# A change to a kernel

A Trainium2 kernel in raw Bass. Each change is traced through the code before it is run; then its result is given, and at the end why.

## The inputs

From the reference program:

~~~python
D_MODEL = 1024
BATCH = 1
SEQ = 512
DEPTH = 2
MEM_LEN = 256
EPS = 1e-6
POS_OFFSET_MAX = 1024
N_GROUPS_MIX = 4
GROUP_W = 256
D_MIX = N_GROUPS_MIX * GROUP_W
MLA_HEADS = 4
MLA_Q_RANK = 256
MLA_KV_RANK = 128
MLA_NOPE = 64
MLA_ROPE = 32
MLA_QK_DIM = MLA_NOPE + MLA_ROPE
MLA_V = GROUP_W // MLA_HEADS
ROPE_THETA = 10000.0
Q_BLOCK = 128
POOL_WINDOWS = (2, 4, 8, 16)
POOL_GROUP = GROUP_W // len(POOL_WINDOWS)
SWA_HEADS = 4
SWA_KV_HEADS = 2
SWA_HEAD_DIM = GROUP_W // SWA_HEADS
SWA_WINDOW = 128
CONV_W = 3
CONV_CH = GROUP_W
A_COLS = MLA_Q_RANK + MLA_KV_RANK + MLA_ROPE
B_COLS = GROUP_W
C_COLS = (SWA_HEADS + 2 * SWA_KV_HEADS) * SWA_HEAD_DIM
D_COLS = 3 * CONV_CH
IN_COLS = A_COLS + B_COLS + C_COLS + D_COLS
XA_HEADS = 4
XA_HEAD_DIM = 64
N_EXPERT_GROUPS = 4
EXPERTS_PER_GROUP = 8
N_EXPERTS = N_EXPERT_GROUPS * EXPERTS_PER_GROUP
TOP_K = 2
D_EXPERT = 256
MOE_BLOCK = 256
kernel_name = "hybrid_parallel_heads_mla_pool_swa_conv_hmoe"
~~~

The reference program's inputs, by name, type and shape:

~~~text
x: float32 [1, 512, 1024]
mem: float32 [1, 256, 1024]
positions: int32 [1, 512]
norm_mix: float32 [2, 1024]
w_in: float32 [2, 1024, 1952]
mla_g_cq: float32 [2, 256]
mla_w_uq: float32 [2, 256, 384]
mla_g_ckv: float32 [2, 128]
mla_w_ukv: float32 [2, 128, 512]
mla_g_q: float32 [2, 96]
mla_g_k: float32 [2, 96]
pool_w: float32 [2, 4, 64, 64]
pool_scale: float32 [2, 256]
swa_g_q: float32 [2, 64]
swa_g_k: float32 [2, 64]
swa_sinks: float32 [2, 4]
conv_w: float32 [2, 3, 256]
conv_b: float32 [2, 256]
mix_out_norm: float32 [2, 1024]
w_mix_out: float32 [2, 1024, 1024]
norm_xa: float32 [2, 1024]
norm_mem: float32 [2, 1024]
xa_w_q: float32 [2, 1024, 256]
xa_w_kv: float32 [2, 1024, 512]
xa_g_q: float32 [2, 64]
xa_g_k: float32 [2, 64]
xa_w_o: float32 [2, 256, 1024]
norm_ffn: float32 [2, 1024]
w_group: float32 [2, 1024, 4]
b_group: float32 [2, 4]
w_expert: float32 [2, 1024, 32]
b_expert: float32 [2, 32]
w_gate: float32 [2, 32, 1024, 256]
w_up: float32 [2, 32, 1024, 256]
w_down: float32 [2, 32, 256, 1024]
~~~

## The kernel

This version passes the check below. Parts that the changes do not touch are left out, as marked.

~~~python
from contextlib import ExitStack
import concourse.bass as bass
from concourse import mybir
import math
import numpy as np
ALU = mybir.AluOpType
ACT = mybir.ActivationFunctionType
F32 = mybir.dt.float32
F32R = mybir.dt.float32r
BF16 = mybir.dt.bfloat16
I32 = mybir.dt.int32
AX_X = mybir.AxisListType.X
P = 128
SEQ = 512
D = 1024
DEPTH = 2
KD = D // P
NT = SEQ // P
MEM = 256
NM = MEM // P
EPS = 1e-6
GW = 256
HD = 64
QK = 96
# ... lines 25 to 33 left out
NG = 4
NE = 32
EPG = NE // NG
FF = 256
SLOTS = 64
# ... lines 39 to 55 left out
        self.full = [0] * 8
# ... lines 57 to 59 left out
    def use(self, name, bank, frees=1):
# ... lines 61 to 159 left out
def moe_plan():
# ... lines 161 to 175 left out
            b.use(("down", p, h), 6 + h, frees=2)
    for n in range(8):
# ... lines 178 to 185 stand in the diff
    max_ready=24, p_ready=24, pn_ready=24, x_updated=2 * NT, qx_copied=NT,
    qx_reduced=NT, qx_ready=NT, qxT_ready=NT, oTx_ready=2, xhi_ready=NT, xlo_ready=1,
    M_ready=1, exp_arg=1, exp_done=1, route_ready=1, layer_done=1,
# ... lines 189 to 193 left out
def build(nc, a, out):
# ... lines 195 to 199 left out
    with ctx:
        base = 16512
        def at(name, shape, dt, offset):
            return nc.alloc_sbuf_tensor_at(name, shape, dt, offset=base + offset)
# ... lines 204 to 209 stand in the diff
        qkA = at("qkA", [P, NT, 8, QK], F32, o + 16384)
        sqO = at("sqO", [P, 2, SEQ], F32, o + 16384)
# ... lines 212 to 216 left out
        w_uq = at("w_uq", [P, 2, 4 * QK], F32, o + 14336)
        w_ukv = at("w_ukv", [P, 512], F32, o + 17408)
# ... lines 219 to 224 left out
        X = at("X", [P, NT, D], F32, o)
# ... lines 226 to 233 left out
        ring1 = at("ring1", [P, KD, 544], F32, o)
        xlo = at("xlo", [P, NT, D], F32R, o)
# ... lines 236 to 243 stand in the diff
        qTx = at("qTx", [P, 2, SEQ], F32, o + 6144)
        oTx = at("oTx", [P, 2, SEQ], F32, o + 10240)
        yhi = at("yhi", [P, 2, D], F32R, o)
# ... lines 247 to 249 left out
        xn = at("xn", [P, 2, D], F32, o)
        cqT = at("cqT", [P, 3, SEQ], F32, o)
        sqC = at("sqC", [P, 2, 384], F32, o + 8192)
# ... lines 253 to 292 left out
        vX = small("vX", [P, NM, GW])
        gains = small("gains", [P, 4, KD])
# ... lines 295 to 304 left out
        b_rt = small("b_rt", [P, 36])
        stat = small("stat", [P, 32])
        rsq_h = small("rsq_h", [P, 32])
        rsq_t = small("rsq_t", [P, 32])
        ssq_x = small("ssq_x", [P, NT])
        rstd_x = small("rstd_x", [P, NT])
# ... lines 311 to 316 left out
        mem_s = small("mem_s", [P, 2, NM])
# ... lines 318 to 331 left out
        ps = ctx.enter_context(nc.psum_tensor("ps", [P, 8, 512], F32))
        S = {n: ctx.enter_context(nc.semaphore(n)) for n in (*LAYER_COUNTS, *MOE_COUNTS)}
        bank_full = [ctx.enter_context(nc.semaphore(f"bank_full{i}")) for i in range(8)]
        bank_free = [ctx.enter_context(nc.semaphore(f"bank_free{i}")) for i in range(8)]
        moe_full = [ctx.enter_context(nc.semaphore(f"moe_full{i}")) for i in range(8)]
        moe_free = [ctx.enter_context(nc.semaphore(f"moe_free{i}")) for i in range(8)]
        ring_in = [ctx.enter_context(nc.semaphore(f"ring_in{i}")) for i in range(2)]
# ... lines 339 to 345 stand in the diff
        OVF_PE, OVF_ACT, OVF_DVE = 7, 2, 8
        def done(l, name, n):
            return l * LAYER_COUNTS[name] + n
        def mdone(lb, name, n):
            return lb * MOE_COUNTS[name] + n
        def full(eng, l, name):
            bank, n, _ = dense.job[name]
            eng.wait_ge(bank_full[bank], l * dense.full[bank] + n)
            return ps[:, bank, :]
# ... lines 355 to 362 left out
        def freed(name):
            return bank_free[dense.job[name][0]]
        def mfreed(name):
            return moe_free[moe.job[name][0]]
        def wait_apart(eng, semaphore, value):
            eng.wait_ge(semaphore, value)
            eng.sem_inc(waited, 1)
        x_d = a["x"].rearrange("b (t p) d -> p (b t) d", p=P)
        out_d = out.rearrange("b (t p) d -> p (b t) d", p=P)
        mem_d = a["mem"].rearrange("b (t p) d -> p (b t) d", p=P)
        pos_d = a["positions"].rearrange("b (t p) -> p (b t)", p=P)
        def lay(name, l):
            return a[name][bass.ds(l, 1)]
# ... lines 376 to 378 left out
        wu_d = a["w_up"].rearrange("l e (p c) n -> (l e) p (c n)", c=KD)
        wd_d = a["w_down"].rearrange("l e (p c) n -> (l e) p (c n)", c=2)
        def expert(w, e):
# ... lines 382 to 388 stand in the diff
            eng.wait_ge(ring_in[1], (l * RING1_DMAS + n) * 16)
# ... lines 390 to 396 stand in the diff
                wait_apart(sp, bank_full[bank], l * dense.full[bank] + n)
            def load_mix(ring, q, l, n):
                w = lay("w_mix_out", l)[:, :, n * 512:(n + 1) * 512]
                def rows(r0, k):
                    return w[:, r0:r0 + k * P, :].rearrange("l (c p) n -> p (l c) n", p=P)
                sp.dma_start(ring[:, 0:2, 0:512], rows(GW, 2)).then_inc(ring_in[q], 16)
                sp.dma_start(ring[:, 2:4, 0:512], rows(3 * GW, 2)).then_inc(ring_in[q], 16)
# ... lines 404 to 408 left out
            def load_pair(l, pair_of_layer, ps_):
                for j in range(2):
                    s = 2 * ps_ + j
                    e = l * NE + pair_of_layer * 2 + j
                    flat = wgu[s][:].rearrange("p u c n -> p u (c n)")
                    sp.dma_start(flat[:, 0, :], expert(wg_d, e)).then_inc(slot_in[s], 16)
# ... lines 415 to 431 stand in the diff
                read(l, ("A", 2))
# ... lines 433 to 446 left out
                for p in range(2, PPB):
                    sp.wait_ge(slots_read[p % 2], l * 8 + 1 + p // 2)
                    load_pair(l, p, p % 2)
                with sp.Fori(1, BATCHES) as b:
# ... lines 451 to 457 stand in the diff
                    wait_apart(sp, slots_read[0], l * 8 + 8 + 1)
                    with sp.Fori(0, n_ovf) as q:
                        e = sp.value_load(ovf[0:1, bass.ds(q + 2, 1)], min_val=0, max_val=NE - 1)
# ... lines 461 to 468 left out
            sp.wait_ge(S["layer_done"], DEPTH + 1)
            sp.dma_start(out_d, X[:]).then_inc(x_out, 16)
            sp.wait_ge(x_out, 16)
        @block.gpsimd
        def _(pool):
            pool.dma_start(pos_i[:], pos_d, allow_slow_non_contiguous=True).then_inc(pos_in, 16)
# ... lines 475 to 503 left out
            pool.nop().then_inc(init_pool, 1)
            n_dma = 0
            def load(dst, src):
                nonlocal n_dma
                n_dma += 1
# ... lines 509 to 523 stand in the diff
                    load(g_qk[0:NOPE, i:i + 1], g[:, 0:NOPE].rearrange("l p -> p l"))
                for i, name in enumerate(("swa_g_q", "swa_g_k", "xa_g_q", "xa_g_k")):
# ... lines 526 to 538 left out
                for half in range(2):
                    load(g_out[half * HALF:(half + 1) * HALF, 6:8],
                         g[:, 2 * GW + half * P:2 * GW + (half + 1) * P].rearrange("l (c p) -> p (l c)", p=HALF))
                load(w_rt[:, :, 0:NG], cols("w_group", l, 0, NG))
# ... lines 543 to 548 stand in the diff
            def copy(dst, src, scale=1.0):
                return nc.scalar.activation(dst, src, ACT.Copy, scale=scale)
            def square(dst, src, **kw):
# ... lines 552 to 567 stand in the diff
                        kind, pair, t, nk = list_[n]
                        u = first + n
# ... lines 570 to 573 left out
                        for h in range(2):
                            bank = full(act, l, ("S", list_[n], h))
                            nc.scalar.activation(Pr[:, n % 4, h, 0:L], bank[:, 0:L], ACT.Exp,
                                                 bias=neg_max[:, n % 4, h:h + 1],
                                                 accum_out=den[:, n % 4, h:h + 1]
                                                 ).then_inc(freed(("S", list_[n], h)), 1)
# ... lines 580 to 582 left out
                        act.nop().then_inc(S["p_ready"], 1)
                    if 2 <= n <= len(list_) + 1:
                        nk = list_[n - 2][3]
                        bank = full(act, l, ("T", list_[n - 2], 0))
                        copy(PT[:, n % 2, 0, 0:nk * P], bank[:, 0:nk * P]
                             ).then_inc(freed(("T", list_[n - 2], 0)), 1)
                    if 3 <= n <= len(list_) + 2 and list_[n - 3][2] == NT - 1:
                        kind, pair = list_[n - 3][:2]
                        bank = full(act, l, ("O", kind, pair))
                        if kind == "xa":
                            copy(oTx[:, pair], bank).then_inc(freed(("O", kind, pair)), 1)
                            act.drain()
                            act.nop().then_inc(S["oTx_ready"], 1)
                        else:
                            if kind == "mla":
                                full(act, l, ("stY", stat_of(("swa", pair))))
                            square(sqO[:, pair], bank).then_inc(freed(("O", kind, pair)), 1)
                            act.drain()
# ... lines 601 to 629 stand in the diff
                        act.wait_ge(S["uC_reduced"], done(l, "uC_reduced", t - 1))
                    bank = full(act, l, ("uC", t, 0))
                    copy(kr[:, t], bank[:, 0:ROPE])
                    square(sqC[:, t % 2, 0:ROPE], bank[:, 0:ROPE], accum_out=ssq_kr[:, t:t + 1])
                    act.drain()
                    copy(qkC[:, t, 0:GW].rearrange("p (g k d) -> p k g d", g=2, k=2),
                         bank[:, ROPE:ROPE + GW].rearrange("p (k g d) -> p k g d", g=2, k=2)
                         ).then_inc(freed(("uC", t, 0)), 1)
                    bank = full(act, l, ("uC", t, 1))
                    copy(vC[:, t], bank[:, P:2 * P])
                    copy(qkC[:, t, GW:], bank[:, 0:P]).then_inc(freed(("uC", t, 1)), 1)
# ... lines 641 to 643 left out
                    act.nop().then_inc(S["uC_copied"], 1)
                for i in range(NM):
                    bank = full(act, l, ("kxT", i))
                    copy(kTx[:, :, i * P:(i + 1) * P], bank[:, 0:2 * P].rearrange("p (c m) -> p c m", c=2),
                         scale=g_qk[:, 5:6]).then_inc(freed(("kxT", i)), 1)
                    act.drain()
                    act.nop().then_inc(S["xa_kv_ready"], 1)
                act.wait_ge(S["uC_reduced"], done(l, "uC_reduced", NT))
                for m in range(3):
                    bank = full(act, l, ("A", m))
                    square(sqA[:, m], bank).then_inc(freed(("A", m)), 1)
                    act.drain()
                    act.nop().then_inc(S["sqA_ready"], 1)
                full(act, l, ("stA",))
                for m in range(2):
# ... lines 659 to 662 left out
                    copy(U0[:, 16:528], bank).then_inc(freed(("B", m)), 1)
                    act.drain()
                    act.nop().then_inc(S["u_ready"], 1)
                act.wait_ge(S["sA_ready"], done(l, "sA_ready", 1))
                for t in range(NT):
# ... lines 668 to 670 left out
                    copy(qkA[:, t, 0:4], bank[:, 0:384].rearrange("p (h d) -> p h d", h=4), scale=sA[:, t, 0:1]).then_inc(freed(("qA", t)), 1)
# ... lines 672 to 674 left out
                    copy(vA[:, t].rearrange("p (h d) -> p h d", h=4), kv[:, :, 1, :],
                         scale=sA[:, t, 1:2]).then_inc(freed(("kvA", t)), 1)
# ... lines 677 to 680 left out
                    act.nop().then_inc(S["qkA_copied"], 1)
                for t in range(NT):
                    bank = full(act, l, ("cT", t))
                    copy(qTC[:, :, t * P:(t + 1) * P], bank[:, 0:2 * P].rearrange("p (c m) -> p c m", c=2),
                         scale=g_qk[:, 2:3]).then_inc(freed(("cT", t)), 1)
                    act.drain()
                    act.nop().then_inc(S["cT_ready"], 1)
                def gate_copy(i, name):
# ... lines 689 to 691 left out
                    copy(U0[:, 0:SEQ], bank).then_inc(freed(name), 1)
                    act.drain()
                    act.nop().then_inc(S["c_ready"], 1)
                def pool_square(m):
# ... lines 696 to 698 left out
                    square(sqY[:, 0:SEQ], bank, scale=pool_s[:, m:m + 1]).then_inc(freed(("pool", m)), 1)
                    act.drain()
                    act.nop().then_inc(S["sqY_ready"], 1)
                def conv_square(m):
# ... lines 703 to 706 left out
                    act.nop().then_inc(S["sqY_ready"], 1)
                def query_transposed(t):
                    bank = full(act, l, ("qAT", t))
                    copy(qTA[0:QK, :, t * P:(t + 1) * P], bank[0:QK].rearrange("p (h m) -> p h m", h=4),
                         scale=g_qk[0:QK, 0:1]).then_inc(freed(("qAT", t)), 1)
                    act.drain()
                    act.nop().then_inc(S["qkAT_ready"], 1)
# ... lines 714 to 722 left out
                query_transposed(3)
                conv_square(0)
# ... lines 725 to 740 stand in the diff
                    bank = full(act, l, ("qxT", t))
                    copy(qTx[:, :, t * P:(t + 1) * P], bank[:, 0:2 * P].rearrange("p (c m) -> p c m", c=2),
                         scale=g_qk[:, 4:5]).then_inc(freed(("qxT", t)), 1)
                    act.drain()
# ... lines 745 to 754 stand in the diff
                nc.scalar.activation(rt[:, 11, 0:NT], rt[:, 11, 0:NT], ACT.Exp)
                act.drain()
                act.nop().then_inc(S["exp_done"], 1)
                with act.Fori(0, BATCHES) as b:
                    lb = l * BATCHES + b
                    for c in range(0, KD, 2):
                        bank = mfull(act, lb, ("gather", c))
                        copy(xgT[:, c], bank, scale=gains[:, 2, c:c + 1]).then_inc(mfreed(("gather", c)), 1)
                        act.drain()
                        act.nop().then_inc(S["xg_ready"], 1)
                    for p in range(PPB):
                        bank = mfull(act, lb, ("GT", p))
                        copy(Wt[:, p % 2], bank).then_inc(mfreed(("GT", p)), 1)
                        act.drain()
                        act.nop().then_inc(S["Wt_ready"], 1)
# ... lines 770 to 774 left out
                        act.nop().then_inc(S["silu_ready"], 1)
# ... lines 776 to 779 left out
                        act.nop().then_inc(S["hhT_ready"], 1)
                        for h in range(2):
                            bank = mfull(act, lb, ("down", p, h))
                            if p == 0 and h == 0:
                                act.wait_ge(S["ws_ready"], mdone(lb, "ws_ready", 1))
                            copy(yhi[:, p % 2, h * 512:(h + 1) * 512], bank, scale=ws[:, p:p + 1]
# ... lines 786 to 792 stand in the diff
                    with act.Fori(0, n_ovf) as q:
# ... lines 794 to 798 left out
                        copy(yhi[0:SLOTS, 0].rearrange("p (h n) -> p h n", h=2), ps[0:SLOTS, 6:8, :],
                             scale=wsq[0:SLOTS]).then_inc(ovf_act, 1)
        @block.vector
        def _(dve):
            tt, ts, stt = nc.vector.tensor_tensor, nc.vector.tensor_scalar, nc.vector.scalar_tensor_tensor
            def signal(name):
                dve.drain()
                dve.nop().then_inc(S[name], 1)
            def mean_eps(dst, src, n):
                ts(dst, src, 1.0 / n, EPS, ALU.mult, ALU.add)
            def rsqrt(dst, v, n):
                h, w = rsq_h[:, 0:n], rsq_t[:, 0:n]
                dve.drain()
                ts(h, v, -0.5, None, ALU.mult)
                ts(dst.bitcast(I32), v.bitcast(I32), 1, None, ALU.logical_shift_right)
                dve.drain()
                ts(dst.bitcast(I32), dst.bitcast(I32), -1.0, RSQRT_MAGIC, ALU.mult, ALU.add)
                for _ in range(3):
                    dve.drain()
                    tt(w, dst, dst, ALU.mult)
                    dve.drain()
                    tt(w, w, h, ALU.mult)
                    dve.drain()
                    stt(dst, w, 1.5, dst, ALU.add, ALU.mult)
                dve.drain()
# ... lines 824 to 826 left out
            def transposed(l, s, t, gain):
                for h in range(2):
                    bank = full(dve, l, ("xT", s, t, h))
                    g = gains[:, gain, 4 * h:4 * h + 4].unsqueeze(2).to_broadcast([P, 4, P])
# ... lines 831 to 840 stand in the diff
                    if n < len(list_):
# ... lines 842 to 868 left out
                    if 2 <= n <= len(list_) + 1:
                        nk = list_[n - 2][3]
                        bank = full(dve, l, ("T", list_[n - 2], 1))
                        nc.vector.tensor_copy(PT[:, n % 2, 1, 0:nk * P], bank[:, 0:nk * P]
                                              ).then_inc(freed(("T", list_[n - 2], 1)), 1)
                    if 3 <= n <= len(list_) + 2 and list_[n - 3][2] == NT - 1 and list_[n - 3][0] != "xa":
# ... lines 875 to 877 left out
                        ts(yT[:, c], bank, g_out[:, c:c + 1], None, ALU.mult).then_inc(freed(("O", kind2, pair2)), 1)
# ... lines 879 to 881 left out
            def evacuate_stat(l, c):
                bank = full(dve, l, ("stY", c))
                nc.vector.tensor_copy(ssqY[:, c], bank[:, 0:NT]).then_inc(freed(("stY", c)), 1)
            def argmax_first(vals, n, m, oh, tmp):
# ... lines 886 to 893 left out
                tt(oh, io, rt[:, 15, 0:NT].unsqueeze(2).to_broadcast([P, NT, n]), ALU.is_equal)
                dve.drain()
# ... lines 896 to 902 stand in the diff
            posf = rope0[:, 3, 0, 0:NT]
# ... lines 904 to 927 left out
            dve.nop().then_inc(rope_arg, 1)
# ... lines 929 to 932 left out
            ts(past[:, 0:7], iota[:, 1:8], float(SLOTS), None, ALU.mult)
            nc.vector.memset(ovf_f[:], 0.0)
            dve.drain()
# ... lines 936 to 950 stand in the diff
                        g = gains[:, 3, 4 * h:4 * h + 4].unsqueeze(2).to_broadcast([P, 4, P])
# ... lines 952 to 957 stand in the diff
                    g1 = g_rope[:, i, 0:16].unsqueeze(1).to_broadcast([P, NT, 16])
                    g2 = g_rope[:, i, 16:32].unsqueeze(1).to_broadcast([P, NT, 16])
                    tt(table[:, :, 0, 0:16], cossin[:, 0], g1, ALU.mult)
# ... lines 961 to 968 stand in the diff
                                            sqC[:, i, 0:GW].rearrange("p (h d) -> p h d", h=4), AX_X, ALU.add)
# ... lines 970 to 975 stand in the diff
                    tt(knx[:, i].rearrange("p (h d) -> p h d", h=4), bank[:, 0:GW].rearrange("p (h d) -> p h d", h=4),
                       r, ALU.mult).then_inc(freed(("kvx", i)), 1)
                    signal("kx_ready")
# ... lines 979 to 1010 left out
                for m in range(3):
                    bank = emptied(dve, l, ("A", m))
                    ts(cqT[:, m], bank, g_cq[:, m:m + 1], None, ALU.mult).then_inc(freed(("A", m)), 1)
# ... lines 1014 to 1018 left out
                ts(st[:, :, 1], v[:, :, 1], 1.0 / KVR, EPS, ALU.mult, ALU.add).then_inc(freed(("stA",)), 1)
                rsqrt(flat(sA), stat[:, 0:8], 8)
                signal("sA_ready")
                for m in range(2):
# ... lines 1023 to 1040 left out
                    dve.nop().then_inc(S["u_free"], 1)
                    dve.nop().then_inc(S["pooled_ready"], 1)
# ... lines 1043 to 1049 left out
                for t in range(NT):
                    bank = emptied(dve, l, ("cT", t))
                    ts(kTC[:, t * P:(t + 1) * P], bank[:, 2 * P:3 * P], g_qk[:, 3:4], None,
                       ALU.mult).then_inc(freed(("cT", t)), 1)
# ... lines 1054 to 1070 left out
                def conv_in(i, name):
# ... lines 1072 to 1074 left out
                    tt(U1[:, 2:514], bank, U0[:, 0:SEQ], ALU.mult).then_inc(freed(name), 1)
# ... lines 1076 to 1083 left out
                def conv_gate(i, name):
                    bank = full(dve, l, name)
                    tt(U2[:, 0:SEQ], bank, U2[:, 0:SEQ], ALU.mult).then_inc(freed(name), 1)
# ... lines 1087 to 1089 left out
                def pool_out(m):
                    bank = emptied(dve, l, ("pool", m))
                    ts(yT[:, m], bank, pool_s[:, 2 + m:3 + m], None, ALU.mult).then_inc(freed(("pool", m)), 1)
                    signal("yT_ready")
                def key_transposed(t):
                    bank = full(dve, l, ("kAT", t))
                    ts(kTA[0:QK, :, t * P:(t + 1) * P], bank[0:QK].rearrange("p (h m) -> p h m", h=4),
                       g_qk[0:QK, 1:2], None, ALU.mult).then_inc(freed(("kAT", t)), 1)
# ... lines 1098 to 1119 left out
                for t in range(NT):
                    for g in range(NG):
                        for h in range(2):
                            bank = full(dve, l, ("mix", t, g, h))
                            xh = X[:, t, h * 512:(h + 1) * 512]
                            stt(xh, bank, rstdY[:, g, t:t + 1], xh, ALU.mult, ALU.add
                                ).then_inc(freed(("mix", t, g, h)), 1)
# ... lines 1127 to 1136 stand in the diff
                                            sqx[:, t % 2].rearrange("p (h d) -> p h d", h=4), AX_X, ALU.add)
                    signal("qx_reduced")
# ... lines 1139 to 1147 left out
                for t in range(NT):
                    for h in range(2):
                        bank = full(dve, l, ("wo", t, h))
                        xh = X[:, t, h * 512:(h + 1) * 512]
# ... lines 1152 to 1161 stand in the diff
                signal("xlo_ready")
                def r32(i):
                    return rt[:, i].rearrange("p (t e) -> p t e", t=NT)
                def r4(i):
                    return rt[:, i, 0:16].rearrange("p (t e) -> p t e", t=NT)
                def r1(i):
# ... lines 1168 to 1176 stand in the diff
                argmax_first(r4(0), NG, r1(2), r4(3), r4(4))
                tt(r4(4), r4(0), r1(2).to_broadcast([P, NT, NG]), ALU.subtract)
# ... lines 1179 to 1263 left out
                dve.nop().then_inc(freed(("rank",)), 1)
# ... lines 1265 to 1305 left out
                with dve.If(n_ovf > 0):
                    with dve.Fori(0, n_ovf) as q:
                        tile = before + q
                        def step():
                            dve.drain()
                            dve.nop().then_inc(ovf_dve, 1)
# ... lines 1312 to 1353 left out
        def _(pe):
# ... lines 1355 to 1369 left out
            def flip(out_, in_):
# ... lines 1371 to 1381 stand in the diff
                for c in range(KD):
# ... lines 1383 to 1445 left out
            def sum_channels(l, c, n, sq):
                pe.wait_ge(S["sqY_ready"], done(l, "sqY_ready", n))
                bank = bank_of(l, ("stY", c))
                for t in range(NT):
                    last = mm(bank[:, t:t + 1], sq[:, t * P:(t + 1) * P], ones[:, 0:1], start=True, stop=True)
# ... lines 1451 to 1458 stand in the diff
                            last = flip(bank[:, c * P:(c + 1) * P], memx[:, i, 4 * h + c::KD])
                        last.then_inc(filled(("memT", i, h)), 1)
                ring0_wait(pe, l, 1)
                for i in range(NM):
                    pe.wait_ge(S["hmT_ready"], done(l, "hmT_ready", 2 * i + 2))
# ... lines 1464 to 1467 left out
                for t in range(NT):
                    pe.wait_ge(S["hT_ready"], done(l, "hT_ready", 2 * t + 2))
                    tokens(l, ("uC", t, 0), hT, t, ring1, 0, ROPE + GW)
                    tokens(l, ("uC", t, 1), hT, t, ring1, ROPE + GW, 544)
                for i in range(NM):
                    pe.wait_ge(S["kx_ready"], done(l, "kx_ready", i + 1))
# ... lines 1474 to 1492 left out
                pe.wait_ge(params_in, (l + 1) * PARAM_DMAS * 16)
                for t in range(NT):
# ... lines 1495 to 1500 left out
                    mm(bank, cqT[:, 2, q], w_ukv[:], start=True, stop=True).then_inc(filled(("kvA", t)), 1)
# ... lines 1502 to 1559 left out
                for t in range(NT):
                    pe.wait_ge(S["hT_ready"], done(l, "hT_ready", 2 * NT + 2 * t + 2))
# ... lines 1562 to 1568 left out
                pe.wait_ge(S["xa_kv_ready"], done(l, "xa_kv_ready", 2 * NM))
# ... lines 1570 to 1572 left out
                for t in range(NT):
                    for h in range(2):
# ... lines 1575 to 1579 left out
                        last.then_inc(filled(("wo", t, h)), 1)
# ... lines 1581 to 1584 left out
                for t in range(NT):
                    pe.wait_ge(S["hT_ready"], done(l, "hT_ready", 4 * NT + 2 * t + 2))
# ... lines 1587 to 1596 left out
                for j in range(NT):
                    last = mm(bank[:, NT * NE:(NT + 1) * NE], ones16[:], M16[:, j, :], start=j == 0, stop=j == NT - 1)
# ... lines 1599 to 1605 stand in the diff
                    for c in range(KD):
                        bank = mbank_of(lb, ("gather", c))
# ... lines 1608 to 1612 left out
                    pe.nop().then_inc(S["gathered"], 1)
# ... lines 1614 to 1619 left out
                    pe.wait_ge(S["xg_ready"], mdone(lb, "xg_ready", KD))
# ... lines 1621 to 1627 left out
                    for p in range(PPB):
# ... lines 1629 to 1661 left out
                        pe.nop().then_inc(slots_read[p % 2], 1)
# ... lines 1663 to 1728 left out
~~~

## The check

Each version is built for the chip and then run in the instruction-level simulator with its race detector on. The run must end, and the outputs must be finite and agree with the reference within bounds. A version can fail by a data race, a semaphore race, a deadlock, NaN or inf, wrong values, a read of memory that it has not written, or a refusal by the build. The simulator fills memory that was never written with NaN and refuses most reads of bytes that still belong to an earlier tile.

## Change 1, to the kernel above

~~~diff
--- before.py
+++ after.py
@@ -178,8 +178,8 @@
         b.use(("comb", PPB - 1, n), n % 4)
     return b
 LAYER_COUNTS = dict(
-    mem_ssq=1, mem_rstd=1, memx_ready=NM, hmT_ready=2 * NM, kx_squared=NM, kx_ready=NM,
-    xa_kv_ready=2 * NM, x_ssq=1 + 2 * NT, x_rstd=1 + 2 * NT, xn_ready=3 * NT, hT_ready=6 * NT,
+    mem_ssq=1, mem_rstd=1, hmT_ready=2 * NM, kx_squared=NM, kx_ready=NM,
+    xa_kv_ready=2 * NM, x_ssq=3, x_rstd=3, xn_ready=NT, hT_ready=6 * NT,
     uC_copied=NT, uC_reduced=NT, qC_ready=NT, cT_ready=2 * NT, sqA_ready=3, cqT_ready=3,
     sA_ready=1, u_ready=2, u_free=2, pooled_ready=2, qkA_copied=NT, qkA_reduced=NT,
     qkA_ready=NT, qkAT_ready=2 * NT, c_ready=2, z_done=2, yD_ready=2, sqY_ready=8, yT_ready=8,
@@ -204,6 +204,8 @@
         E_BYTES = 3 * 8192
         wgu = [at(f"wgu{s}", [P, 2, KD, FF], F32, s * E_BYTES) for s in range(4)]
         wdn = [at(f"wdn{s}", [P, 2, D], F32, s * E_BYTES + 16384) for s in range(4)]
+        memx = at("memx", [P, NM, D], F32, 0)
+        hmT = at("hmT", [P, KD, MEM], F32, 8192)
         o = 2 * E_BYTES
         qTA = at("qTA", [P, 4, SEQ], F32, o)
         kTA = at("kTA", [P, 4, SEQ], F32, o + 8192)
@@ -236,8 +238,6 @@
         M16 = at("M16", [P, NT, NE], BF16, o + 16384)
         o += 17408
         yT = at("yT", [P, 8, SEQ], F32, o)
-        memx = at("memx", [P, NM, D], F32, o)
-        hmT = at("hmT", [P, KD, MEM], F32, o + 8192)
         qkC = at("qkC", [P, NT, 384], F32, o + 8192)
         qx = at("qx", [P, NT, GW], F32, o)
         sqx = at("sqx", [P, 2, GW], F32, o + 4096)
@@ -339,7 +339,8 @@
         slot_in = [ctx.enter_context(nc.semaphore(f"slot_in{i}")) for i in range(4)]
         slots_read = [ctx.enter_context(nc.semaphore(f"slots_read{i}")) for i in range(2)]
         sem = lambda n: ctx.enter_context(nc.semaphore(n))
-        x_in, mem_in, pos_in, params_in, x_out = map(sem, ("x_in", "mem_in", "pos_in", "params_in", "x_out"))
+        x_in, mem_in, pos_in, gains_in, params_in, x_out = map(
+            sem, ("x_in", "mem_in", "pos_in", "gains_in", "params_in", "x_out"))
         consts, init_pool, init_dve, sin_ready = map(sem, ("consts", "init_pool", "init_dve", "sin_ready"))
         rope_arg, waited = map(sem, ("rope_arg", "waited"))
         ovf_w, ovf_pe, ovf_act, ovf_dve = map(sem, ("ovf_w", "ovf_pe", "ovf_act", "ovf_dve"))
@@ -382,7 +383,7 @@
             return w[bass.ds(e, 1)].rearrange("e p n -> p (e n)")
         RING0_DMAS = 9
         RING1_DMAS = 12
-        PARAM_DMAS = 37
+        PARAM_DMAS = 35
         def ring0_wait(eng, l, n):
             eng.wait_ge(ring_in[0], (l * RING0_DMAS + n) * 16)
         def ring1_wait(eng, l, n):
@@ -390,7 +391,6 @@
         block = ctx.enter_context(nc.Block())
         @block.sync
         def _(sp):
-            sp.dma_start(memx[:], mem_d).then_inc(mem_in, 16)
             sp.dma_start(X[:], x_d).then_inc(x_in, 16)
             def read(l, name):
                 bank, n, _ = dense.job[name]
@@ -415,17 +415,16 @@
                     sp.dma_start(flat[:, 1, :], expert(wu_d, e)).then_inc(slot_in[s], 16)
                     sp.dma_start(wdn[s][:].rearrange("p c n -> p (c n)"), expert(wd_d, e)).then_inc(slot_in[s], 16)
             with sp.Fori(0, DEPTH) as l:
+                sp.wait_ge(slots_read[0], l * 8 + 1)
+                sp.dma_start(memx[:], mem_d).then_inc(mem_in, 16)
                 sp.wait_ge(S["gathered"], l * BATCHES + 1)
                 sp.dma_start(ring0[:], cols("xa_w_kv", l, 0, 512)).then_inc(ring_in[0], 16)
                 sp.dma_start(ring1[:, :, 0:ROPE], cols("w_in", l, C_B - ROPE, C_B)).then_inc(ring_in[1], 16)
                 sp.dma_start(ring1[:, :, ROPE:544], cols("w_in", l, C_C, C_D)).then_inc(ring_in[1], 16)
-                with sp.If(l > 0):
-                    sp.wait_ge(S["layer_done"], l + 1)
-                    sp.dma_start(memx[:], mem_d).then_inc(mem_in, 16)
-                sp.wait_ge(slots_read[0], l * 8 + 1)
-                load_pair(l, 0, 0)
                 read(l, ("kvx", NM - 1))
                 sp.dma_start(ring0[:, :, 0:384], cols("w_in", l, 0, 384)).then_inc(ring_in[0], 16)
+                sp.wait_ge(S["mem_rstd"], done(l, "mem_rstd", 1))
+                load_pair(l, 0, 0)
                 read(l, ("uC", NT - 1, 1))
                 sp.dma_start(ring1[:, :, 0:256], cols("w_in", l, C_B, C_C)).then_inc(ring_in[1], 16)
                 sp.dma_start(ring1[:, :, 256:512], cols("w_in", l, C_D + 256, C_D + 512)).then_inc(ring_in[1], 16)
@@ -451,7 +450,7 @@
                     for p in range(PPB):
                         sp.wait_ge(slots_read[p % 2], l * 8 + b * 2 + 1 + p // 2)
                         load_pair(l, b * PPB + p, p % 2)
-                wait_apart(sp, S["route_ready"], l + 1)
+                wait_apart(sp, S["route_ready"], l + 2)
                 n_ovf = sp.value_load(ovf[0:1, 0:1], min_val=0, max_val=OVF - 1)
                 before = sp.value_load(ovf[0:1, 1:2], min_val=0, max_val=DEPTH * OVF)
                 with sp.If(n_ovf > 0):
@@ -509,15 +508,17 @@
                 pool.dma_start(dst, src, allow_slow_non_contiguous=True).then_inc(params_in, 16)
             def across(src, n):
                 return src.partition_broadcast(n)
+            def load_gain(i, name, semaphore):
+                pool.dma_start(gains[:, i, :], lay(name, l).rearrange("l (p c) -> p (l c)", c=KD),
+                               allow_slow_non_contiguous=True).then_inc(semaphore, 16)
             with pool.Fori(0, DEPTH) as l:
-                n_dma = 0
-                pool.wait_ge(S["layer_done"], l + 1)
-                for i, name in enumerate(("norm_mix", "norm_xa", "norm_ffn", "norm_mem")):
-                    load(gains[:, i, :], lay(name, l).rearrange("l (p c) -> p (l c)", c=KD))
+                n_dma = 2
+                pool.wait_ge(S["route_ready"], l + 1)
+                load_gain(3, "norm_mem", gains_in)
+                load_gain(0, "norm_mix", gains_in)
+                load_gain(1, "norm_xa", params_in)
                 load(g_cq[:, 0:2], lay("mla_g_cq", l).rearrange("l (c p) -> p (l c)", p=P))
                 load(g_cq[:, 2:3], lay("mla_g_ckv", l).rearrange("l (c p) -> p (l c)", p=P))
-                load(w_uq[:], lay("mla_w_uq", l).rearrange("l (c p) n -> p (l c) n", p=P))
-                load(w_ukv[:], lay("mla_w_ukv", l).rearrange("l p n -> p (l n)"))
                 for i, name in enumerate(("mla_g_q", "mla_g_k")):
                     g = lay(name, l)
                     load(g_rope[:, i, :], g[0, NOPE:QK].partition_broadcast(P))
@@ -543,6 +544,10 @@
                 load(w_rt[:, :, NG:NG + NE], cols("w_expert", l, 0, NE))
                 load(b_rt[:, 0:NG], lay("b_group", l)[0].partition_broadcast(P))
                 load(b_rt[:, NG:NG + NE], lay("b_expert", l)[0].partition_broadcast(P))
+                pool.wait_ge(S["layer_done"], l + 1)
+                load_gain(2, "norm_ffn", params_in)
+                load(w_uq[:], lay("mla_w_uq", l).rearrange("l (c p) n -> p (l c) n", p=P))
+                load(w_ukv[:], lay("mla_w_ukv", l).rearrange("l p n -> p (l n)"))
             assert n_dma == PARAM_DMAS, n_dma
         @block.scalar
         def _(act):
@@ -552,16 +557,17 @@
                 return nc.scalar.activation(dst, src, ACT.Square, **kw)
             act.wait_ge(rope_arg, 1)
             nc.scalar.activation(cossin[:], rope0[:, 4:6], ACT.Sin).then_inc(sin_ready, 1)
-            def normalise(l, s, t):
-                act.wait_ge(S["x_rstd"], done(l, "x_rstd", 1 if s == 0 else 2 + NT * (s - 1) + t))
+            def normalise(l, t):
+                act.wait_ge(S["x_rstd"], done(l, "x_rstd", 1))
                 if t >= 2:
-                    full(act, l, ("xT", s, t - 2, 1))
+                    full(act, l, ("xT", 0, t - 2, 1))
                 copy(xn[:, t % 2], X[:, t], scale=rstd_x[:, t:t + 1]).then_inc(S["xn_ready"], 1)
             def sum_squares(l, s, t):
                 act.wait_ge(S["x_updated"], done(l, "x_updated", NT * (s - 1) + t + 1))
                 square(xn[:, t % 2], X[:, t], accum_out=ssq_x[:, t:t + 1])
                 act.drain()
-                act.nop().then_inc(S["x_ssq"], 1)
+                if t == NT - 1:
+                    act.nop().then_inc(S["x_ssq"], 1)
             def attend(l, list_, first):
                 for n in range(len(list_) + 4):
                     if n < len(list_):
@@ -601,29 +607,27 @@
                             act.nop().then_inc(S["sqY_ready"], 1)
             with act.Fori(0, DEPTH) as l:
                 act.wait_ge(S["layer_done"], l + 1)
+                act.wait_ge(x_in, 16)
+                for t in range(NT):
+                    square(xn[:, t % 2], X[:, t], accum_out=ssq_x[:, t:t + 1])
+                    act.drain()
+                act.nop().then_inc(S["x_ssq"], 1)
                 act.wait_ge(mem_in, (l + 1) * 16)
                 for i in range(NM):
                     square(xn[:, i], memx[:, i], accum_out=mem_s[:, 0, i:i + 1])
-                act.drain()
+                    act.drain()
                 act.nop().then_inc(S["mem_ssq"], 1)
-                act.wait_ge(x_in, 16)
-                for t in range(NT):
-                    square(xn[:, t % 2], X[:, t], accum_out=ssq_x[:, t:t + 1])
-                    act.drain()
-                act.nop().then_inc(S["x_ssq"], 1)
+                normalise(l, 0)
+                normalise(l, 1)
                 act.wait_ge(S["mem_rstd"], done(l, "mem_rstd", 1))
                 for i in range(NM):
-                    copy(memx[:, i], memx[:, i], scale=mem_s[:, 1, i:i + 1]).then_inc(S["memx_ready"], 1)
-                normalise(l, 0, 0)
-                normalise(l, 0, 1)
-                for i in range(NM):
                     bank = full(act, l, ("kvx", i))
-                    copy(vX[:, i], bank[:, GW:]).then_inc(S["xa_kv_ready"], 1)
-                    square(sqC[:, i, 0:GW], bank[:, 0:GW]).then_inc(freed(("kvx", i)), 1)
+                    copy(vX[:, i], bank[:, GW:], scale=mem_s[:, 1, i:i + 1]).then_inc(S["xa_kv_ready"], 1)
+                    square(sqC[:, i, 0:GW], bank[:, 0:GW], scale=mem_s[:, 1, i:i + 1]).then_inc(freed(("kvx", i)), 1)
                     act.drain()
                     act.nop().then_inc(S["kx_squared"], 1)
-                normalise(l, 0, 2)
-                normalise(l, 0, 3)
+                normalise(l, 2)
+                normalise(l, 3)
                 act.wait_ge(S["kx_ready"], done(l, "kx_ready", NM))
                 for t in range(NT):
                     if t >= 2:
@@ -725,16 +729,14 @@
                 conv_square(1)
                 attend(l, units, 0)
                 for t in range(NT):
-                    if t >= 2:
-                        full(act, l, ("xT", 1, t - 2, 1))
                     sum_squares(l, 1, t)
-                    normalise(l, 1, t)
+                act.wait_ge(S["x_rstd"], done(l, "x_rstd", 2))
                 for t in range(NT):
                     bank = full(act, l, ("qx", t))
                     if t >= 2:
                         act.wait_ge(S["qx_reduced"], done(l, "qx_reduced", t - 1))
-                    copy(qx[:, t], bank[:, 0:GW])
-                    square(sqx[:, t % 2], bank[:, 0:GW]).then_inc(freed(("qx", t)), 1)
+                    copy(qx[:, t], bank[:, 0:GW], scale=rstd_x[:, t:t + 1])
+                    square(sqx[:, t % 2], bank[:, 0:GW], scale=rstd_x[:, t:t + 1]).then_inc(freed(("qx", t)), 1)
                     act.drain()
                     act.nop().then_inc(S["qx_copied"], 1)
                 for t in range(NT):
@@ -745,10 +747,10 @@
                     act.nop().then_inc(S["qxT_ready"], 1)
                 attend(l, cross, len(units))
                 for t in range(NT):
-                    if t >= 2:
-                        full(act, l, ("xT", 2, t - 2, 1))
                     sum_squares(l, 2, t)
-                    normalise(l, 2, t)
+                act.wait_ge(S["x_rstd"], done(l, "x_rstd", 3))
+                full(act, l, ("wo", NT - 1, 1))
+                for t in range(NT):
                     copy(xhi[:, t], X[:, t], scale=rstd_x[:, t:t + 1]).then_inc(S["xhi_ready"], 1)
                 act.wait_ge(S["exp_arg"], done(l, "exp_arg", 1))
                 nc.scalar.activation(rt[:, 4, 0:NT * NG], rt[:, 4, 0:NT * NG], ACT.Exp)
@@ -786,7 +788,7 @@
                                  ).then_inc(mfreed(("down", p, h)), 1)
                             act.drain()
                             act.nop().then_inc(S["yhi_ready"], 1)
-                wait_apart(act, S["route_ready"], l + 1)
+                wait_apart(act, S["route_ready"], l + 2)
                 n_ovf = act.value_load(ovf[0:1, 0:1], min_val=0, max_val=OVF - 1)
                 before = act.value_load(ovf[0:1, 1:2], min_val=0, max_val=DEPTH * OVF)
                 with act.If(n_ovf > 0):
@@ -831,10 +833,10 @@
                     tt(hT[:, 4 * h:4 * h + 4, t * P:(t + 1) * P], bank.rearrange("p (c m) -> p c m", c=4), g,
                        ALU.mult).then_inc(freed(("xT", s, t, h)), 1)
                     signal("hT_ready")
-            def tile_rstd(l, s, t):
-                dve.wait_ge(S["x_ssq"], done(l, "x_ssq", 2 + NT * (s - 1) + t))
-                mean_eps(stat[:, 0:1], ssq_x[:, t:t + 1], D)
-                rsqrt(rstd_x[:, t:t + 1], stat[:, 0:1], 1)
+            def stream_rstd(l, s):
+                dve.wait_ge(S["x_ssq"], done(l, "x_ssq", s + 1))
+                mean_eps(stat[:, 0:NT], ssq_x[:], D)
+                rsqrt(rstd_x[:], stat[:, 0:NT], NT)
                 signal("x_rstd")
             def attend(l, list_, first):
                 for n in range(len(list_) + 4):
@@ -896,7 +898,7 @@
             for bank in range(8):
                 dve.sem_inc(bank_free[bank], 1)
                 dve.sem_inc(moe_free[bank], 1)
-            for s_ in (*slots_read, S["layer_done"], S["gathered"]):
+            for s_ in (*slots_read, S["layer_done"], S["gathered"], S["route_ready"]):
                 dve.sem_inc(s_, 1)
             dve.wait_ge(init_pool, 1)
             dve.wait_ge(pos_in, 16)
@@ -936,15 +938,7 @@
             dve.nop().then_inc(init_dve, 1)
             dve.wait_ge(sin_ready, 1)
             with dve.Fori(0, DEPTH) as l:
-                dve.wait_ge(S["mem_ssq"], done(l, "mem_ssq", 1))
-                mean_eps(stat[:, 0:NM], mem_s[:, 0], D)
-                rsqrt(mem_s[:, 1], stat[:, 0:NM], NM)
-                signal("mem_rstd")
-                dve.wait_ge(S["x_ssq"], done(l, "x_ssq", 1))
-                mean_eps(stat[:, 0:NT], ssq_x[:], D)
-                rsqrt(rstd_x[:], stat[:, 0:NT], NT)
-                signal("x_rstd")
-                dve.wait_ge(params_in, (l + 1) * PARAM_DMAS * 16)
+                dve.wait_ge(gains_in, (l + 1) * 2 * 16)
                 for i in range(NM):
                     for h in range(2):
                         bank = full(dve, l, ("memT", i, h))
@@ -952,6 +946,14 @@
                         tt(hmT[:, 4 * h:4 * h + 4, i * P:(i + 1) * P], bank.rearrange("p (c m) -> p c m", c=4), g,
                            ALU.mult).then_inc(freed(("memT", i, h)), 1)
                         signal("hmT_ready")
+                stream_rstd(l, 0)
+                dve.wait_ge(S["mem_ssq"], done(l, "mem_ssq", 1))
+                mean_eps(stat[:, 0:NM], mem_s[:, 0], D)
+                rsqrt(mem_s[:, 1], stat[:, 0:NM], NM)
+                signal("mem_rstd")
+                for t in range(NT):
+                    transposed(l, 0, t, 0)
+                dve.wait_ge(params_in, (l + 1) * PARAM_DMAS * 16)
                 tt(pool_s[:, 2:4], pool_s[:, 0:2], g_out[:, 0:2], ALU.mult)
                 nc.vector.memset(g_qk[HD:QK, 0:2], 1.0)
                 for table, i in ((rope_q, 0), (rope_k, 1)):
@@ -961,8 +963,6 @@
                     tt(table[:, :, 0, 16:32], cossin[:, 0], g2, ALU.mult)
                     stt(table[:, :, 1, 0:16], cossin[:, 1], -1.0, g2, ALU.mult, ALU.mult)
                     tt(table[:, :, 1, 16:32], cossin[:, 1], g1, ALU.mult)
-                for t in range(NT):
-                    transposed(l, 0, t, 0)
                 dve.wait_ge(S["kx_squared"], done(l, "kx_squared", NM))
                 for i in range(NM):
                     nc.vector.tensor_reduce(stat[:, 8 + 4 * i:12 + 4 * i].unsqueeze(2),
@@ -970,6 +970,10 @@
                 dve.drain()
                 mean_eps(stat[:, 0:8], stat[:, 8:16], HD)
                 rsqrt(stat[:, 16:24], stat[:, 0:8], 8)
+                for i in range(NM):
+                    ts(stat[:, 16 + 4 * i:20 + 4 * i], stat[:, 16 + 4 * i:20 + 4 * i], mem_s[:, 1, i:i + 1], None,
+                       ALU.mult)
+                dve.drain()
                 for i in range(NM):
                     bank = full(dve, l, ("kvx", i))
                     r = stat[:, 16 + 4 * i:20 + 4 * i].unsqueeze(2).to_broadcast([P, 4, HD])
@@ -1127,10 +1131,9 @@
                         dve.drain()
                     dve.nop().then_inc(S["x_updated"], 1)
                     if t > 0:
-                        tile_rstd(l, 1, t - 1)
                         transposed(l, 1, t - 1, 1)
-                tile_rstd(l, 1, NT - 1)
                 transposed(l, 1, NT - 1, 1)
+                stream_rstd(l, 1)
                 for t in range(NT):
                     dve.wait_ge(S["qx_copied"], done(l, "qx_copied", t + 1))
                     nc.vector.tensor_reduce(rC[:, t, 0:4].unsqueeze(2),
@@ -1152,10 +1155,9 @@
                         tt(xh, bank, xh, ALU.add).then_inc(freed(("wo", t, h)), 1)
                     signal("x_updated")
                     if t > 0:
-                        tile_rstd(l, 2, t - 1)
                         transposed(l, 2, t - 1, 2)
-                tile_rstd(l, 2, NT - 1)
                 transposed(l, 2, NT - 1, 2)
+                stream_rstd(l, 2)
                 dve.wait_ge(S["xhi_ready"], done(l, "xhi_ready", NT))
                 for t in range(NT):
                     stt(xlo[:, t], X[:, t], rstd_x[:, t:t + 1], xhi[:, t].bitcast(F32), ALU.mult, ALU.subtract)
@@ -1168,9 +1170,12 @@
                     return rt[:, i, 0:NT].unsqueeze(2)
                 bank = full(dve, l, ("route",))
                 lg = bank[:, 0:36 * NT].rearrange("p (t e) -> p t e", t=NT)
-                tt(r4(0), lg[:, :, 0:NG], b_rt[:, 0:NG].unsqueeze(1).to_broadcast([P, NT, NG]), ALU.add)
-                tt(r32(1), lg[:, :, NG:36], b_rt[:, NG:36].unsqueeze(1).to_broadcast([P, NT, NE]), ALU.add
+                tt(r4(0), lg[:, :, 0:NG], rstd_x[:].unsqueeze(2).to_broadcast([P, NT, NG]), ALU.mult)
+                tt(r32(1), lg[:, :, NG:36], rstd_x[:].unsqueeze(2).to_broadcast([P, NT, NE]), ALU.mult
                    ).then_inc(freed(("route",)), 1)
+                dve.drain()
+                tt(r4(0), r4(0), b_rt[:, 0:NG].unsqueeze(1).to_broadcast([P, NT, NG]), ALU.add)
+                tt(r32(1), r32(1), b_rt[:, NG:36].unsqueeze(1).to_broadcast([P, NT, NE]), ALU.add)
                 dve.drain()
                 nc.vector.tensor_reduce(r1(2), r4(0), AX_X, ALU.max)
                 dve.drain()
@@ -1371,11 +1376,16 @@
                 k = in_.shape[0]
                 return nc.tensor.transpose(out_, in_, ident[0:k, 0:k])
             def transpose_tile(l, s, t):
-                pe.wait_ge(S["xn_ready"], done(l, "xn_ready", NT * s + t + 1))
+                if s == 0:
+                    pe.wait_ge(S["xn_ready"], done(l, "xn_ready", t + 1))
+                    tile = xn[:, t % 2]
+                else:
+                    pe.wait_ge(S["x_updated"], done(l, "x_updated", NT * (s - 1) + t + 1))
+                    tile = X[:, t]
                 for h in range(2):
                     bank = bank_of(l, ("xT", s, t, h))
                     for c in range(4):
-                        last = flip(bank[:, c * P:(c + 1) * P], xn[:, t % 2, 4 * h + c::KD])
+                        last = flip(bank[:, c * P:(c + 1) * P], tile[:, 4 * h + c::KD])
                     last.then_inc(filled(("xT", s, t, h)), 1)
             def tokens(l, name, lhs, t, w, c0, c1, n=0):
                 bank = bank_of(l, name)
@@ -1451,8 +1461,9 @@
                 last.then_inc(filled(("stY", c)), 1)
             pe.wait_ge(init_pool, 1)
             with pe.Fori(0, DEPTH) as l:
+                pe.wait_ge(S["layer_done"], l + 1)
                 for i in range(NM):
-                    pe.wait_ge(S["memx_ready"], done(l, "memx_ready", i + 1))
+                    pe.wait_ge(mem_in, (l + 1) * 16)
                     for h in range(2):
                         bank = bank_of(l, ("memT", i, h))
                         for c in range(4):
@@ -1599,7 +1610,7 @@
                 last.then_inc(filled(("rank",)), 1)
                 wait_apart(pe, S["xhi_ready"], done(l, "xhi_ready", NT))
                 wait_apart(pe, S["xlo_ready"], done(l, "xlo_ready", 1))
-                wait_apart(pe, S["route_ready"], l + 1)
+                wait_apart(pe, S["route_ready"], l + 2)
                 with pe.Fori(0, BATCHES) as b:
                     lb = l * BATCHES + b
                     pe.wait_ge(S["G_ready"], mdone(lb, "G_ready", 1))
~~~

### Trace

1. Hunks in order.
- Counts: `memx_ready` goes; `x_ssq` and `x_rstd` become 3, `xn_ready` NT.
- `memx`, `hmT` move to offsets 0 and 8192, under `wgu[0]`.
- New semaphore `gains_in`; `PARAM_DMAS` 37 to 35.
- SP: `memx` is loaded in every layer after `slots_read[0]`; `load_pair(l, 0, 0)` moves behind `kvx` and `mem_rstd`.
- `route_ready` gets an initial 1; its waits become `l + 2`; Pool waits for `l + 1`.
- Pool: small parameters load early, `norm_ffn`, `w_uq`, `w_ukv` after `layer_done`.
- ACT: order of squares; rstd applied on `kvx` and `qx` evacuation; `xhi` after all of stream 2.
- DVE: `stream_rstd`, new order at layer start, rstd folded into `stat` and the logits.
- PE: transposes raw `X` and raw `memx`, and waits for `layer_done`.

2. Space and bytes. `memx` is 2·1024·4 = 8192 bytes, `hmT` 8·256·4 = 8192. Together they fill 0 to 16384, exactly `wgu[0]` (2·8·256·4). `wdn[0]` starts at 16384 and is untouched. The move adds no space.

3. Does `load_pair(l, 0, 0)` overwrite `memx` or `hmT` too soon? Their readers are the ACT squares, the PE transposes and the `kvx` matmuls; DVE writes `hmT`. `read(l, ("kvx", NM - 1))` follows all `kvx` matmuls, which follow the transposes and `hmT_ready` in PE order. The squares drain, then `mem_ssq`, then DVE signals `mem_rstd`, on which SP waits. All accesses are covered.

4. Does the `memx` DMA overwrite weights in use? In layer 0, `slots_read[0] >= 1` is met by the initial increment. In layer 1 the value is 9, after the eight reads of the pair 0 slots. That covers the batch loop. The removed `sp.If(l > 0)` also took away a `layer_done` wait, which previously covered overflow tiles as well. SP loads overflow weights after `slots_read[0]` reaches `l*8+9`, so slot 0 is plausibly their home. Whether SP waits on `ovf_pe` after the last tile lies in lines 461 to 468, left out. The printed lines establish neither the slot nor an unordered read, and the path needs an expert with more than 64 tokens where the mean is 512·2/32 = 32. This stays the open risk.

5. `mem_in`: layer 0 reaches 16, layer 1 reaches 32. The next increment follows `slots_read[0]` at 9, raised by PE after its own wait and after ACT's, since SP's `mem_rstd` wait stands in between. No wait can be met by the wrong increment.

6. Parameter count. Formerly 4 gains plus 33 others. Now `n_dma = 2` counts `norm_xa` and `norm_ffn`, and the same 33 follow: 35, matching the assert. `gains_in` gets 2 per layer: 32, then 64, with DVE waiting for `(l + 1) * 2 * 16`. Both are full totals, as the Trainium skill's DMA page demands, since an intermediate value does not say which bytes landed.

7. Can layer 1's early parameters overwrite layer 0's in use? Pool waits `route_ready >= 2`, signalled by DVE after routing. `gains` 0, 1 and 3 were last read in the `transposed` calls and `hmT`; `b_rt` in the logits add; `w_rt` in matmuls before `("route",)` was full; `g_qk` by ACT before cross attention. `gains[:, 2]`, which ACT reads in every batch, is loaded only after `layer_done`, as are the aliased `w_uq` and `w_ukv`. The placement of a few other parameters is left out.

8. `route_ready` values: initial 1, then 2 after layer 0, 3 after layer 1. SP, ACT and PE wait 2 and 3; Pool waits 1 and 2. Consistent. Increments come from one engine's program.

9. Start of layer, for deadlock. DVE waits `gains_in`, then the memT banks. PE needs `layer_done` and `mem_in`; SP's DMA needs only `slots_read[0]`. ACT posts `x_ssq`, then `mem_ssq`, then waits `x_rstd` in `normalise(l, 0)`. DVE after `hmT` does `stream_rstd(l, 0)`, then `mem_rstd`. ACT next empties `kvx`, which needs `hmT_ready` and ring 0; SP has issued that ring load after `gathered`. `normalise(l, 2)` waits on xT 0, already supplied by `normalise(l, 0)`. `transposed` t = 2, 3 waits for PE, hence for ACT after its `kvx` copies; ACT's wait for `kx_ready` comes after `normalise(l, 3)`. No cycle in the printed lines. The exact PE order at 1464 to 1467 is left out.

10. PE at layer start: `memx_ready` used to imply `layer_done`. Without it PSUM banks might be reused under overflow or MoE reads, as dense and MoE counts are separate. The added `pe.wait_ge(S["layer_done"], l + 1)` restores that order.

11. PE on raw `X`, stream 1. `x_updated` for t is posted after a drain; PE reads `X[:, t]` while DVE updates `X[:, t+1]`, other bytes. DVE writes `X` again in the `wo` loop only after `transposed(l, 1, NT - 1, 1)` saw the transposes full. Stream 2: the next writes come after routing. ACT and PE both only read `X`.

12. `xn`: for streams 1 and 2 PE no longer reads it, so removing `full(("xT", s, t-2, 1))` is harmless; ACT drains between squares. For stream 0, t = 2 still waits for xT 0, and t = 3 for xT 1.

13. Counts: `x_ssq` rises once per stream, at s = 0, 1, 2; `stream_rstd` waits `s + 1` = 1, 2, 3. `x_rstd` waits are 1, 2, 3. Is `rstd_x` overwritten under ACT's `qx` copies? Stream 2's `x_ssq` comes later in ACT's program, after drains, so no.

14. Values. The `kvx` output has memory tokens on partitions; `vX` takes `mem_s[:, 1, i]`, the squares are of scaled keys, and `stat` 16 to 23 is multiplied by the same rstd before it scales the raw bank. That equals normalising a scaled key. `ts` follows the trailing drain of `rsqrt` and is drained before use. `qx` is scaled in copy and square alike. The logits are multiplied by `rstd_x`, drained, then biased: linear in the row scale, hence correct. Each multiply has one PSUM input, which VectorE allows.

15. `xhi`: does it overwrite what PE reads? All copies follow `x_rstd` 3 and `full(("wo", NT - 1, 1))`, later than before. `xlo` still follows `xhi_ready` at NT. `rstd_x` holds stream 2's values in both.

16. Weighing: counts, aliases, waits and algebra mostly close on printed lines; the overflow tail of step 4 does not. The riskiest new access is the `memx` DMA into slot 0. For the batch loop, `sp.wait_ge(slots_read[0], l * 8 + 1)` closes it, and against the later weights the `kvx` and `mem_rstd` waits do. A pass is expected, with a race at overflow as the remaining chance.

Verdict before the run: it passes the check (chance of passing: 73 in 100).

### Result

The version passed the check.

## Why change 1 passed

A near version failed with a data race:

~~~text
PsumBankConflict: PSUM bank conflict (core 0): PE WRITE(ps) and the earlier DVE READ(ps) both use PSUM bank 0, partitions 0-31, and nothing orders them: the earlier instruction is DVE instruction #825 and engine PE is only synchronized with DVE instructions through #824.
Prior Instruction I-3908 : DVE TensorTensor wait:S[moe_full0]>=R[DVE_tmp_3905] out=[dt.float32@X_73_set+2048:[[4096, 128], [1, 512]]] in=[dt.float32@ps_set:[[4096, 128], [1, 512]], dt.float32@X_73_set+2048:[[4096, 128], [1, 512]]] op=AluOpType.add  update:S[moe_free0]++1
[cut]
~~~

From that version to this one:

~~~diff
--- before.py
+++ after.py
@@ -1462,4 +1462,5 @@
             pe.wait_ge(init_pool, 1)
             with pe.Fori(0, DEPTH) as l:
+                pe.wait_ge(S["layer_done"], l + 1)
                 for i in range(NM):
                     pe.wait_ge(mem_in, (l + 1) * 16)
~~~

The easiest place to break was PE's start of a layer. The old wait on `memx_ready` carried an order: ACT raised it only after `act.wait_ge(S["layer_done"], l + 1)`. The change removes that signal and leaves `pe.wait_ge(mem_in, (l + 1) * 16)`. The `memx` DMA behind it waits only for `slots_read[0]`, which PE raises itself, so it says nothing of DVE's last PSUM reads in the layer before.

The bank semaphores do not help either. Dense jobs and MoE jobs count on separate sets, `bank_free` and `moe_free`.

The near version lacked only `pe.wait_ge(S["layer_done"], l + 1)`. Its message shows a DVE add that waits on `moe_full0`, reads PSUM bank 0, writes `X` and updates `moe_free0`. PE was synchronized only through DVE #824, and the read is #825. The PE writer is not printed; it is likely a `memT` transpose of the next layer. With the wait in place, that write comes after the previous layer's last reads.

The deciding rule is in the message and on the PSUM page: two engines' accesses to one bank and quadrant must be ordered. The page reports a hardware error for such overlaps on trn2. The near version was not run on a chip, and the simulator pass proves nothing there.

The trace in hindsight. The forecast was right. Step 10 decided it: it saw that `memx_ready` had implied `layer_done`, that dense and MoE counts are separate, and that the added wait restores the order. Step 16, however, picked the `memx` DMA as the riskiest access, while the near run broke at the PSUM handover of step 10.

Step 8's "one engine's program" rests on left-out lines, since only the initial `route_ready` increment is printed. Step 9 leaves PE's order between `memT` and `uC` unseen, and step 14 relies on the end of `rsqrt`, which is printed. The pass settles the deadlock and value doubts for this input. Step 4's overflow doubt stays open: nothing printed shows that a tile overflowed.

To carry over. When a change removes a signal that a consumer waited on, list the orders it carried from other engines, above all where PSUM banks pass between job sets with separate full and free semaphores.
